# A change to a kernel

A Trainium2 kernel in raw Bass for eight cores. Each change is traced through the code before it is run; then its result is given, and at the end why.

## The inputs

From the reference program:

~~~python
D_MODEL = 1024
BATCH = 8
SEQ = 2048
DEPTH = 1
HG_HEADS = 4
HG_KEY_DIM = 128
HG_VAL_DIM = 128
HG_KEY_WIDTH = HG_HEADS * HG_KEY_DIM
HG_VAL_WIDTH = HG_HEADS * HG_VAL_DIM
HG_CHUNK = 64
ATT_GROUPS = ((128, 1), (512, 4), (2048, 16))
N_ATT_GROUPS = 3
ATT_HEADS = 8
ATT_HEAD_DIM = 64
ATT_WIDTH = ATT_HEADS * ATT_HEAD_DIM
ATT_BLOCK = 128
ALIBI_MAX = 8.0
D_FF = 2816
IN_SIZES = (HG_KEY_WIDTH, HG_KEY_WIDTH, HG_VAL_WIDTH, HG_VAL_WIDTH, N_ATT_GROUPS * 3 * ATT_WIDTH, D_MODEL, D_MODEL)
IN_COLS = sum(IN_SIZES)
EPS = 1e-6
NEG_INF = -1e30
kernel_name = "hybrid_hgrn2_dilated_alibi_macaron"
def setup_inputs(seed: int = 0) -> dict:
    key = jax.random.key(seed)
    ks = jax.random.split(key, 16)
    def nrm(k, shape, scale):
        return jax.random.normal(k, shape, jnp.float32) * scale
    return {
        "x": nrm(ks[0], (BATCH, SEQ, D_MODEL), 1.0),
        "ffn1_norm": 1.0 + nrm(ks[1], (DEPTH, D_MODEL), 0.02),
        "ffn1_w_gate_up": nrm(ks[2], (DEPTH, D_MODEL, 2 * D_FF), D_MODEL ** -0.5),
        "ffn1_w_down": nrm(ks[3], (DEPTH, D_FF, D_MODEL), D_FF ** -0.5),
        "mix_norm": 1.0 + nrm(ks[4], (DEPTH, D_MODEL), 0.02),
        "w_in": nrm(ks[5], (DEPTH, D_MODEL, IN_COLS), D_MODEL ** -0.5),
        "hg_lower_bounds": nrm(ks[6], (DEPTH + 1, HG_KEY_WIDTH), 0.1),
        "hg_out_norm": 1.0 + nrm(ks[7], (DEPTH, HG_VAL_WIDTH), 0.02),
        "w_branch_hg": nrm(ks[8], (DEPTH, HG_VAL_WIDTH, D_MODEL), HG_VAL_WIDTH ** -0.5),
        "w_branch_att": nrm(ks[9], (DEPTH, ATT_WIDTH, D_MODEL), ATT_WIDTH ** -0.5),
        "w_out": nrm(ks[10], (DEPTH, D_MODEL, D_MODEL), D_MODEL ** -0.5),
        "ffn2_norm": 1.0 + nrm(ks[11], (DEPTH, D_MODEL), 0.02),
        "ffn2_w_gate_up": nrm(ks[12], (DEPTH, D_MODEL, 2 * D_FF), D_MODEL ** -0.5),
        "ffn2_w_down": nrm(ks[13], (DEPTH, D_FF, D_MODEL), D_FF ** -0.5),
        "final_norm": 1.0 + nrm(ks[14], (D_MODEL,), 0.02),
    }
~~~

## The kernel

This version passes the check below. Parts that the changes do not touch are left out, as marked.

~~~python
import bisect
from contextlib import ExitStack
import numpy as np
import concourse.bass as bass
import concourse.mybir as mybir
from concourse.bass_utils import run_bass_kernel_spmd
F32 = mybir.dt.float32
BF16 = mybir.dt.bfloat16
AF = mybir.ActivationFunctionType
ALU = mybir.AluOpType
S = 2048
D = 1024
DFF = 2816
NJ = DFF // 128
EPS = 1e-6
NCORES = 8
ATT_GROUPS = ((128, 1), (512, 4), (2048, 16))
NEG = -30000.0
FFN_GROUPS = ((0, 1, 2, 3, 4, 5, 6), (7, 8, 9, 10, 11, 12, 13), (14, 15, 16, 17, 18, 19, 20, 21))
GMAX = 8
SEM_NS = 80.0
PE_TAIL_NS = 190.0
DMA_NS = 2000.0
DMA_BYTES_PER_NS = 300.0
class Tok:
    __slots__ = ("w", "r", "tw", "tr")
    def __init__(self):
        self.w = None
        self.r = {}
        self.tw = 0.0
        self.tr = 0.0
def toks(*shape):
    if len(shape) == 1:
        return [Tok() for _ in range(shape[0])]
    return [toks(*shape[1:]) for _ in range(shape[0])]
def flat(ts):
    out = []
    for t in ts:
        if isinstance(t, (list, tuple)):
            out.extend(flat(t))
        else:
            out.append(t)
    return out
class DSem:
    def __init__(self, h):
        self.h = h
        self.count = 0
class Stream:
    def __init__(self, name, gen, bias):
        self.name = name
        self.gen = gen
        self.bias = bias
        self.chunk = None
        self.gate = None
        self.done = False
class Prog:
    ENG = ("pe", "act", "dve", "pool", "sp")
    def __init__(self, nc, stack):
# ... lines 59 to 64 left out
        self.esem = {e: stack.enter_context(nc.semaphore("es_" + e)) for e in self.ENG}
        self.nds = 0
        self.chunk = []
        self.events = set()
        self.clk = {e: 0.0 for e in self.ENG}
        self.clk["dma"] = 0.0
    def dsem(self):
        self.nds += 1
        return DSem(self.stack.enter_context(self.nc.semaphore("ds%d" % self.nds)))
    def op(self, eng, fn, reads, writes, ns):
        self.chunk.append(("c", eng, [(fn, flat(reads), flat(writes))], ns, None))
    def dma(self, q, items, ds, nbytes):
        self.chunk.append(("d", q, [(fn, flat(r), flat(w)) for fn, r, w in items], nbytes, ds))
    def ready(self, o):
        kind, eng, items = o[0], o[1], o[2]
        t = 0.0
        for fn, reads, writes in items:
            for k in reads:
                if k.w is not None and not (eng == "pe" and k.w[0] == "E" and k.w[1] == "pe"):
                    t = max(t, k.tw)
            for k in writes:
                if k.w is not None and not (eng == "pe" and k.w[0] == "E" and k.w[1] == "pe"):
                    t = max(t, k.tw)
                t = max(t, k.tr)
        return t
    def start_of(self, chunk):
        t = self.clk[chunk[0][1]]
        for o in chunk:
            t = max(t, self.ready(o))
        return t
# ... lines 95 to 145 left out
    def wait_all(self, eng, evs):
        self.ops[eng].append(dict(waits=list(evs), fn=None, kind="w"))
# ... lines 148 to 183 left out
    def _resolve(self, ev):
        ns = self.need_sorted[ev[1]]
        return self.evval[ev[1]][ns[bisect.bisect_left(ns, ev[2])]]
# ... lines 187 to 216 left out
            def _(h):
                run("pe", h)
            @block.scalar
            def _(h):
                run("act", h)
            @block.vector
            def _(h):
                run("dve", h)
            @block.gpsimd
            def _(h):
                run("pool", h)
            @block.sync
            def _(h):
                run("sp", h)
def build_program():
    nc = bass.Bass("TRN2", target_bir_lowering=False)
    def dram(name, shape, kind="ExternalInput"):
        return nc.dram_tensor(name, list(shape), F32, kind=kind).ap()
# ... lines 235 to 246 left out
    with ExitStack() as st:
        P = Prog(nc, st)
        def sbuf(name, shape, dt):
            return st.enter_context(nc.sbuf_tensor("s_" + name, list(shape), dt))
        vecs = sbuf("vecs", [128, 48], F32)
        cstb = sbuf("cstb", [128, 640], BF16)
        ones_bf = sbuf("ones_bf", [128, 128], BF16)
# ... lines 254 to 256 left out
        sq = [sbuf("sq%d" % i, [128, 512], BF16) for i in range(2)]
        lnv = sbuf("lnv", [128, 512], F32)
        banks = [st.enter_context(nc.psum_tensor("bank%d" % i, [128, 512], F32)) for i in range(8)]
        base = -(-nc.sbuf_base // 64) * 64
        H0, X0 = base, base + 65536 + 32768
        placed = []
        def place(name, shape, dt, off, *ts):
            size = int(np.prod(shape[1:])) * (4 if dt == F32 else 2)
            assert off + size <= nc.sbuf_top, (name, off + size - nc.sbuf_top)
            h = nc.alloc_sbuf_tensor_at("s_" + name, list(shape), dt, offset=off)
            mine = flat(ts)
            for lo, hi, old in placed:
                if lo < off + size and off < hi:
                    for t in mine:
                        for o in old:
                            for key, ev in list(o.r.items()) + ([] if o.w is None else [(o.w[1] if o.w[0] == "E" else ("D", id(o.w[1])), o.w)]):
                                if key not in t.r or t.r[key][2] < ev[2]:
                                    t.r[key] = ev
                            t.tr = max(t.tr, o.tw, o.tr)
            placed.append((off, off + size, mine))
            return h
        def mm_ns(n):
            return max(n, 64) / 2.4 + 3.0
        def act_ns(n):
            return (200.0 + n) / 1.2
        def MM(out, lhsT, rhs, start, stop, reads, writes, n=512, skip=False):
            P.op("pe", lambda h: h.matmul(out, lhsT=lhsT, rhs=rhs, start=start, stop=stop, skip_group_check=skip), reads, writes, mm_ns(n))
        def TR(out, in_, ident_, reads, writes):
            P.op("pe", lambda h: h.transpose(out, in_, ident_), reads, writes, mm_ns(128))
        def ACT(out, in_, func, reads, writes, n=512, **kw):
            P.op("act", lambda h: h.activation(out=out, in_=in_, func=func, **kw), reads, writes, act_ns(n))
        def TT(eng, out, in0, in1, op, reads, writes, ns=690.0):
            P.op(eng, lambda h: h.tensor_tensor(out=out, in0=in0, in1=in1, op=op), reads, writes, ns)
        def STT(out, in0, scalar, in1, op0, op1, reads, writes, ns=720.0):
            P.op("dve", lambda h: h.scalar_tensor_tensor(out=out, in0=in0, scalar=scalar, in1=in1, op0=op0, op1=op1), reads, writes, ns)
        def TS(eng, out, in0, s1, s2, op0, op1, reads, writes, ns):
            P.op(eng, lambda h: h.tensor_scalar(out=out, in0=in0, scalar1=s1, scalar2=s2, op0=op0, op1=op1), reads, writes, ns)
        def CP(eng, out, in_, reads, writes, ns=690.0):
            P.op(eng, lambda h: h.tensor_copy(out=out, in_=in_), reads, writes, ns)
        def MS(eng, ap, val, writes, ns=300.0):
            P.op(eng, lambda h: h.memset(ap, val), (), writes, ns)
        def _dfn(out, in_):
            return lambda h: h.dma_start(out=out, in_=in_)
        def DMAG(q, items, ds, nbytes):
            P.dma(q, [(_dfn(o, i), r, w) for (o, i, r, w) in items], ds, nbytes)
        def DMA(q, out, in_, ds, nbytes, reads=(), writes=()):
            DMAG(q, [(out, in_, reads, writes)], ds, nbytes)
        hT_t = toks(8, 4)
        xn_t = toks(8, 4)
        vecs_t, cst_t, ones_t, oml_t, lbd_t, lnoml_t, lnv_t, rstd_t = toks(8)
        sq_t = toks(2)
        bt = toks(8)
# ... lines 309 to 317 left out
        def tsl(tt):
            return slice(tt * 512, (tt + 1) * 512)
        def setup():
            DMA("sp", vecs[:], vecs_d, P.dsem(), 24576, writes=[vecs_t])
            MS("dve", ones_bf[:], 1.0, [ones_t])
            TT("dve", lbd[:], vecs[:, 40:44], vecs[:, 36:40], ALU.subtract, [vecs_t], [lbd_t], 150.0)
            ACT(oml[:], lbd[:], AF.Sigmoid, [lbd_t], [oml_t], 4)
            ACT(lnoml[:], oml[:], AF.Ln, [oml_t], [lnoml_t], 4)
# ... lines 326 to 342 left out
        def norm_stream(tag, gcol, inplace, after):
            for tt in range(4):
                for c in range(8):
                    yield "h%s_%d_%d" % (tag, c, tt)
                    h_ = box["hT"]
                    ACT(sq[c % 2][:], h_[:, tt, c, :], AF.Square, [hT_t[c][tt]], [sq_t[c % 2]])
                    yield None
                    MM(banks[7][:], ones_bf[:], sq[c % 2][:], c == 0, c == 7, [sq_t[c % 2], ones_t], [bt[7]])
                    yield None
                ACT(lnv[:], banks[7][:], AF.Ln, [bt[7]], [lnv_t], scale=1.0 / D, bias=EPS)
                yield None
                ACT(banks[6][:], lnv[:], AF.Exp, [lnv_t], [bt[6]], scale=-0.5)
                yield None
                for c in range(8):
                    o_, ot = (h_[:, tt, c, :], hT_t[c][tt]) if inplace else (xnT[:, c, tsl(tt)], xn_t[c][tt])
                    STT(o_, h_[:, tt, c, :], vecs[:, gcol + c:gcol + c + 1], banks[6][:], ALU.mult, ALU.mult,
                        [hT_t[c][tt], bt[6], vecs_t], [ot], 745.0)
                    yield None
# ... lines 361 to 368 left out
        def spill(tt):
            DMA("sp", hsp_d[tt], box["hT"][:, tt, :, :].rearrange("p c t -> p (c t)"), P.dsem(), 2097152,
                reads=[hT_t[c][tt] for c in range(8)], writes=[hsp_t[tt]])
        out_ds = [P.dsem() for _ in range(8)]
        def store(tt, q):
            DMA("sp", outT_d[tt, :, q * 2048:(q + 1) * 2048], box["hT"][:, tt, q * 4:(q + 1) * 4, :].rearrange("p c t -> p (c t)"),
                out_ds[tt * 2 + q], 1048576, reads=[hT_t[c][tt] for c in range(q * 4, (q + 1) * 4)])
        ffn_box = {}
        def ffn_pre(which):
            wgu_t = toks(3)
            wgu_sb = [place("wgu%d_%d" % (which, i), [128, 2048], BF16, X0 + i * 4096, wgu_t[i]) for i in range(3)]
            ds_wgu = [P.dsem() for _ in range(3)]
            def load_wgu(j):
                DMA("pool", wgu_sb[j % 3][:], wgu_d[which][j], ds_wgu[j % 3], 1048576, writes=[wgu_t[j % 3]])
            ffn_box[which] = {"load": load_wgu, "sb": wgu_sb, "t": wgu_t}
            return ffn_box[which]
        def ffn_stream(which, xtag, htag):
            wd = wd_d[which]
            act_t, wd_t, sg_t = toks(GMAX, 4), toks(GMAX), toks(2)
            if which == 1:
                pre = ffn_pre(1)
                for j in range(3):
                    pre["load"](j)
                    yield None
            else:
                yield "pre0"
            load_wgu, wgu_sb, wgu_t = ffn_box[which]["load"], ffn_box[which]["sb"], ffn_box[which]["t"]
            sg = [place("sg%d_%d" % (which, i), [128, 512], F32, X0 + 12288 + i * 2048, sg_t[i]) for i in range(2)]
            ds_wd = P.dsem()
            cnt = {"b": 0, "d": 0}
            def gate_up(j, jj, tt):
                w = wgu_sb[j % 3]
                ts = tsl(tt)
                s_ = cnt["b"] % 2
                gb, ub = s_, 2 + s_
                cnt["b"] += 1
                for kc in range(8):
                    MM(banks[gb][:], w[:, kc * 128:(kc + 1) * 128], xnT[:, kc, ts], kc == 0, kc == 7,
                       [wgu_t[j % 3], xn_t[kc][tt]], [bt[gb]])
                yield None
                for kc in range(8):
                    MM(banks[ub][:], w[:, (8 + kc) * 128:(9 + kc) * 128], xnT[:, kc, ts], kc == 0, kc == 7,
                       [wgu_t[j % 3], xn_t[kc][tt]], [bt[ub]])
                yield None
                ACT(sg[s_][:], banks[gb][:], AF.Silu, [bt[gb]], [sg_t[s_]])
                yield None
                TT("dve", actT[:, jj, ts], sg[s_][:], banks[ub][:], ALU.mult, [sg_t[s_], bt[ub]], [act_t[jj][tt]])
                yield None
            def down(grp, m, tt):
                n = len(grp)
                db = 4 + cnt["d"] % 2
                cnt["d"] += 1
                for jj in range(n):
                    MM(banks[db][:], wd_sb[:, jj, m * 128:(m + 1) * 128], actT[:, jj, tsl(tt)], jj == 0, jj == n - 1,
                       [wd_t[jj], act_t[jj][tt]], [bt[db]])
                yield None
                h_ = box["hT"]
                STT(h_[:, tt, m, :], banks[db][:], 0.5, h_[:, tt, m, :], ALU.mult, ALU.add,
                    [bt[db], hT_t[m][tt]], [hT_t[m][tt]], 690.0)
                yield None
            if which == 1:
                yield "w_free"
            actT = place("actT%d" % which, [128, GMAX, S], BF16, X0 + 32768, act_t)
            for tt in range(4):
                yield "xn%s_%d" % (xtag, tt)
                for j in range(3):
                    yield from gate_up(j, j, tt)
            if which == 1:
                yield "w_done"
            wd_sb = place("wd%d" % which, [128, GMAX, 1024], BF16, X0 + 16384, wd_t)
            for gi, grp in enumerate(FFN_GROUPS):
                for jj, j in enumerate(grp):
# ... lines 441 to 450 left out
                if gi < 2:
# ... lines 452 to 454 left out
                    P.events.add("dn%d_%d" % (which, gi))
                else:
                    P.events.add("gu%d_done" % which)
                    for tt in range(4):
# ... lines 459 to 461 left out
            P.events.add("ffn%d_done" % which)
        ring = {}
        def hg_load():
            yield "dn0_1"
            whg_t = toks(8)
            whg_sb = place("whg", [128, 8, 2048], BF16, X0 + 65536, whg_t)
            ring["whg"] = (whg_sb, whg_t)
            for i in (0, 1, 2, 3, 4, 5, 6, 7):
                DMA("pool", whg_sb[:, i, :], whg_d[i], P.dsem(), 1048576, writes=[whg_t[i]])
                yield None
        def hg_proj():
            yield "gu0_done"
            T_t = toks(4)
            rmask_t, = toks(1)
            qg_t, kg_t, sog_t, dcs_t = toks(2), toks(2), toks(2), toks(2)
            v_t = toks(2, 4)
            T = [place("T%d" % i, [128, 512], F32, X0 + i * 2048, T_t[i]) for i in range(4)]
            qg = [place("qg%d" % i, [128, 512], BF16, X0 + 8192 + i * 1024, qg_t[i]) for i in range(2)]
            kg = [place("kg%d" % i, [128, 512], BF16, X0 + 10240 + i * 1024, kg_t[i]) for i in range(2)]
            sog = [place("sog%d" % i, [128, 512], BF16, X0 + 12288 + i * 1024, sog_t[i]) for i in range(2)]
            rmask = place("rmask", [128, 512], BF16, X0 + 14336, rmask_t)
            dcs = [place("dcs%d" % i, [128, 8], F32, X0 + 15360 + i * 32, dcs_t[i]) for i in range(2)]
            vt = [place("v%d" % i, [128, 4, 512], BF16, X0 + 98304 + i * 4096, v_t[i]) for i in range(2)]
            ring["hg"] = (qg, kg, sog, dcs, vt, qg_t, kg_t, sog_t, dcs_t, v_t)
            whg_sb, whg_t = ring["whg"]
            T1, T2, T3, T4 = T
            T1_t, T2_t, T3_t, T4_t = T_t
            MS("dve", rmask[:], 1.0, [rmask_t])
            MS("dve", rmask[:, 0:512:64], 0.0, [rmask_t])
            yield None
            B = 0
            def wcol(s_, kc, hh):
                col = kc * 512 + hh * 128
                return whg_sb[:, 2 * s_ + col // 2048, col % 2048:col % 2048 + 128], whg_t[2 * s_ + col // 2048]
            def proj(s_, hh, tt):
                for half in range(2):
                    for kc in range(half * 4, half * 4 + 4):
                        w, wt = wcol(s_, kc, hh)
                        MM(banks[B][:], w, xnT[:, kc, tsl(tt)], kc == 0, kc == 7, [wt, xn_t[kc][tt]], [bt[B]])
                    yield None
            for tt in range(4):
# ... lines 503 to 505 left out
                for i in range(4):
                    t0 = tt * 512 + i * 128
                    for half in range(2):
                        for kc in range(half * 4, half * 4 + 4):
                            wi = 4 + kc // 4
                            MM(banks[B][:], xnT[:, kc, t0:t0 + 128], whg_sb[:, wi, (kc % 4) * 512:(kc % 4 + 1) * 512], kc == 0, kc == 7,
                               [whg_t[wi], xn_t[kc][tt]], [bt[B]])
                        yield None
                    if P.clk["act"] < P.clk["dve"]:
                        ACT(vt[tt % 2][:, i, :], banks[B][:], AF.Copy, [bt[B]], [v_t[tt % 2][i]])
                    else:
                        CP("dve", vt[tt % 2][:, i, :], banks[B][:], [bt[B]], [v_t[tt % 2][i]])
                    yield None
                for hh in range(4):
                    u = tt * 4 + hh
                    b = u % 2
                    if u >= 2:
                        yield "hb_%d" % (u - 2)
                    yield from proj(1, hh, tt)
                    ACT(T1[:], banks[B][:], AF.Exp, [bt[B]], [T1_t])
                    yield None
                    ACT(T1[:], T1[:], AF.Ln, [T1_t], [T1_t], bias=1.0)
                    yield None
                    ACT(T2[:], T1[:], AF.Exp, [T1_t, lnoml_t], [T2_t], scale=-1.0, bias=lnoml[:, hh:hh + 1])
                    yield None
                    ACT(T3[:], T2[:], AF.Ln, [T2_t], [T3_t], scale=-1.0, bias=1.0)
                    yield None
                    yield from proj(0, hh, tt)
                    P.op("dve", lambda h: h.tensor_tensor_scan(out=T4[:], data0=rmask[:], data1=T3[:], initial=0.0,
                                                               op0=ALU.mult, op1=ALU.add), [rmask_t, T3_t], [T4_t], 1230.0)
                    yield None
                    ACT(T3[:], T4[:], AF.Exp, [T4_t], [T3_t])
                    yield None
                    ACT(T1[:], T4[:], AF.Exp, [T4_t], [T1_t], scale=-1.0)
                    yield None
                    TT("dve", qg[b][:], banks[B][:], T3[:], ALU.mult, [bt[B], T3_t], [qg_t[b]])
                    yield None
                    CP("dve", dcs[b][:], T3[:, 63:512:64], [T3_t], [dcs_t[b]], 200.0)
                    yield None
                    TT("pool", kg[b][:], T2[:], T1[:], ALU.mult, [T2_t, T1_t], [kg_t[b]], 1270.0)
                    yield None
                    P.events.add("hp_%d" % u)
                    yield from proj(3, hh, tt)
                    ACT(T4[:], banks[B][:], AF.Exp, [bt[B]], [T4_t], scale=-1.0)
                    yield None
                    ACT(T4[:], T4[:], AF.Ln, [T4_t], [T4_t], bias=1.0)
                    yield None
                    ACT(T4[:], T4[:], AF.Exp, [T4_t], [T4_t], scale=-1.0)
                    yield None
                    TT("dve", sog[b][:], T4[:], banks[B][:], ALU.mult, [T4_t, bt[B]], [sog_t[b]])
                    yield None
                    P.events.add("hq_%d" % u)
            P.events.add("hproj_done")
        def hg_state():
            yield "ffn0_done"
            yield "hp_0"
            kgk_t, scm_t, lnS_t = toks(3)
            lnS = place("lnS", [128, 512], F32, X0 + 22528, lnS_t)
            S_t = toks(4, 2)
            Sb_t = toks(2, 7)
            Sl_t = toks(4, 2)
            kgk = place("kgk", [128, 512], BF16, X0 + 24576, kgk_t)
            scm = place("scm", [128, 512], BF16, X0 + 25600, scm_t)
            S32 = [place("S32_%d" % i, [128, 2, 128], F32, X0 + 26624 + i * 1024, S_t[i]) for i in range(4)]
            Sb = [place("Sb%d" % i, [128, 7, 128], BF16, X0 + 30720 + i * 1792, Sb_t[i]) for i in range(2)]
            Sl = [place("Sl%d" % i, [128, 2, 128], BF16, X0 + 34304 + i * 512, Sl_t[i]) for i in range(4)]
            y_hg = place("y_hg", [128, 4, S], BF16, X0 + 38912, yhg_t)
            ring["y_hg"] = y_hg
            qg, kg, sog, dcs, vt, qg_t, kg_t, sog_t, dcs_t, v_t = ring["hg"]
            B1, B2 = 1, 2
            b1bf = banks[B1].bitcast(BF16)
            for tt in range(4):
                for hh in range(4):
                    u = tt * 4 + hh
                    b = u % 2
                    vb = tt % 2
                    hc = slice(hh * 128, (hh + 1) * 128)
                    yield "hp_%d" % u
                    for q in range(4):
                        TR(b1bf[:, q * 128:(q + 1) * 128], kg[b][:, q * 128:(q + 1) * 128], ident, [kg_t[b], cst_t], [bt[B1]])
                    yield None
                    CP("dve", kgk[:], b1bf[:, 0:512], [bt[B1]], [kgk_t], 410.0)
                    yield None
                    for q in range(4):
                        qs = slice(q * 128, (q + 1) * 128)
                        MM(banks[B2][:, qs], kg[b][:, qs], qg[b][:, qs], True, True, [kg_t[b], qg_t[b]], [bt[B2]], 128)
                    yield None
                    TT("dve", scm[:], banks[B2][:], mask4, ALU.mult, [bt[B2], cst_t], [scm_t])
                    yield None
                    for q in range(4):
                        for half in range(2):
                            hs = slice(half * 64, (half + 1) * 64)
                            MM(banks[(B1, B2)[half]][:, q * 128:(q + 1) * 128], kgk[hs, q * 128:(q + 1) * 128], vt[vb][hs, q, hc],
                               True, True, [kgk_t, v_t[vb][q]], [bt[(B1, B2)[half]]], 64)
                    yield None
                    for ci in range(8):
                        c = tt * 8 + ci
                        if c == 31:
                            continue
                        pb = (B1, B2)[ci % 2]
                        pc = banks[pb][:, (ci // 2) * 128:(ci // 2 + 1) * 128]
                        new, old = S32[hh][:, c % 2, :], S32[hh][:, (c - 1) % 2, :]
                        if c == 0:
                            CP("dve", new, pc, [bt[pb]], [S_t[hh][0]], 300.0)
                        else:
                            dt_, di = (dcs[b][:, ci - 1:ci], dcs_t[b]) if ci > 0 else (ring["dlast%d" % hh][0], ring["dlast%d" % hh][1])
                            STT(new, old, dt_, pc, ALU.mult, ALU.add, [S_t[hh][(c - 1) % 2], bt[pb], di], [S_t[hh][c % 2]], 420.0)
                        yield None
                        so, so_t = (Sb[b][:, ci, :], Sb_t[b][ci]) if ci < 7 else (Sl[hh][:, tt % 2, :], Sl_t[hh][tt % 2])
                        TS("pool", so, new, dcs[b][:, ci:ci + 1], 1.0, ALU.mult, ALU.mult, [S_t[hh][c % 2], dcs_t[b]], [so_t], 483.0)
                        yield None
                    if tt < 3:
                        if tt == 0:
                            dl_t, = toks(1)
                            dl = place("dl%d" % hh, [128, 1], F32, X0 + 15424 + hh * 32, dl_t)
                            ring["dlast%d" % hh] = (dl[:, 0:1], dl_t)
                        CP("dve", ring["dlast%d" % hh][0], dcs[b][:, 7:8], [dcs_t[b]], [ring["dlast%d" % hh][1]], 120.0)
                        yield None
                    yield "hq_%d" % u
                    for q in range(4):
                        qs = slice(q * 128, (q + 1) * 128)
                        MM(banks[B1][:, qs], vt[vb][:, q, hc], scm[:, qs], True, False, [v_t[vb][q], scm_t], [bt[B1]], 128)
                        for half in range(2):
                            ci = 2 * q + half
                            if tt == 0 and ci == 0:
                                continue
                            so, so_t = (Sb[b][:, ci - 1, :], Sb_t[b][ci - 1]) if ci > 0 else (Sl[hh][:, (tt - 1) % 2, :], Sl_t[hh][(tt - 1) % 2])
                            MM(banks[B1][:, ci * 64:(ci + 1) * 64], so, qg[b][:, ci * 64:(ci + 1) * 64], False, half == 1,
                               [so_t, qg_t[b]], [bt[B1]], 64)
                        yield None
                    ACT(scm[:], banks[B1][:], AF.Square, [bt[B1]], [scm_t])
                    yield None
                    MM(banks[B2][:], ones_bf[:], scm[:], True, True, [scm_t, ones_t], [bt[B2]])
                    yield None
                    ACT(lnS[:], banks[B2][:], AF.Ln, [bt[B2]], [lnS_t], scale=1.0 / 128, bias=EPS)
                    yield None
                    ACT(lnS[:], lnS[:], AF.Exp, [lnS_t], [lnS_t], scale=-0.5)
                    yield None
                    TT("dve", lnS[:], banks[B1][:], lnS[:], ALU.mult, [bt[B1], lnS_t], [lnS_t])
                    yield None
                    STT(y_hg[:, hh, tsl(tt)], lnS[:], vecs[:, 32 + hh:33 + hh], sog[b][:], ALU.mult, ALU.mult,
                        [lnS_t, sog_t[b], vecs_t], [yhg_t[hh][tt]], 750.0)
                    yield None
                    P.events.add("hb_%d" % u)
            P.events.add("hg_done")
        def geom(g):
            window, d = ATT_GROUPS[g]
            nb = S // (128 * d)
            units = [(r, nk) for r in range(d) for nk in range(nb)]
            nq = [256 if nk + 1 < nb else 128 for (r, nk) in units]
            groups, cur, w_ = [], [], 0
            for u in range(16):
                if w_ + nq[u] > 512:
                    groups.append(cur)
                    cur, w_ = [], 0
                cur.append(u)
                w_ += nq[u]
            groups.append(cur)
            gof, pcol = {}, {}
            for m, grp in enumerate(groups):
                off = 0
                for u in grp:
                    gof[u] = m
                    pcol[u] = (m % 4) * 512 + off
                    off += nq[u]
            return d, nb, units, nq, groups, gof, pcol
        at = {}
        def at_load():
            yield "ffn0_done"
            yield "norm1_done"
            w_t, b_t = toks(3), toks(2)
            at["w"] = [place("watt%d" % i, [128, 1024], BF16, X0 + 16384 + i * 2048, w_t[i]) for i in range(3)]
            at["b"] = [place("bias0", [128, 2, 256], F32, X0 + 106496, b_t[0]), place("bias1", [128, 2, 256], F32, X0 + 36864, b_t[1])]
            at["w_t"], at["b_t"] = w_t, b_t
            dsw, dsb = [P.dsem() for _ in range(3)], [P.dsem() for _ in range(2)]
            qR_t, kR_t, vT_t, va_t, vone_t = toks(2, 4), toks(2, 4), toks(4), toks(2, 16), toks(2)
            tmp_t, pT_t, acc_t = toks(2), toks(2, 4), toks(2)
            at["qR"] = [place("qR%d" % i, [128, S], BF16, H0 + i * 4096, qR_t[i]) for i in range(2)]
            at["kR"] = [place("kR%d" % i, [128, S], BF16, H0 + 8192 + i * 4096, kR_t[i]) for i in range(2)]
            at["va"] = [place("vaug%d" % i, [128, 16, 2, 128], BF16, H0 + 16384 + i * 8192, va_t[i], vone_t[i]) for i in range(2)]
            at["acc"] = place("acc", [128, 2, S], F32, H0 + 32768, acc_t)
            at["vT"] = place("vT", [128, S], BF16, H0 + 49152, vT_t)
            at["tmp"] = [place("tmp%d" % i, [128, 512], F32, H0 + 53248 + i * 2048, tmp_t[i]) for i in range(2)]
            at["pT"] = [place("pT%d" % i, [128, 2048], BF16, H0 + 57344 + i * 4096, pT_t[i]) for i in range(2)]
            at.update(qR_t=qR_t, kR_t=kR_t, vT_t=vT_t, va_t=va_t, vone_t=vone_t, tmp_t=tmp_t, pT_t=pT_t, acc_t=acc_t)
            for b in range(2):
                MS("dve", at["va"][b][:, :, :, 64:128], 1.0, [va_t[b], vone_t[b]], 1200.0)
                yield None
            P.events.add("at_ready")
            for k in range(12):
                hp, g = k // 3, k % 3
                if k >= 2:
                    yield "units_%d" % (k - 2)
                DMA("sp", at["b"][k % 2][:], biasT_d[hp, g].rearrange("p (a i) -> p a i", a=2), dsb[k % 2], 262144, writes=[b_t[k % 2]])
                yield None
                P.events.add("bias_%d" % k)
                for s_ in range(3):
                    if k >= 1:
                        yield "part_%d_%d" % (k - 1, s_)
                    DMA("pool", at["w"][s_][:], watt_d[hp, g, s_], dsw[s_], 524288, writes=[w_t[s_]])
                    yield None
                    P.events.add("watt_%d_%d" % (k, s_))
        def at_proj():
            yield "at_ready"
            cntb = {"n": 0}
            def nextb():
                cntb["n"] += 1
                return (3, 2)[cntb["n"] % 2] if "hg_done" in P.events and "at_projdone" not in P.events else 3
            qR, kR, va, vT = at["qR"], at["kR"], at["va"], at["vT"]
            def res_out(t, d, tt):
                L4 = 512 // d
                return t.rearrange("p (r l) -> p r l", r=d)[:, :, tt * L4:(tt + 1) * L4]
            def res_in(bank_ap, d):
                return bank_ap.rearrange("p (l r) -> p r l", r=d)
            for k in range(12):
# ... lines 721 to 726 left out
                for s_ in range(3):
# ... lines 728 to 730 left out
                    for tt in range(4):
                        B = nextb()
                        for half in range(2):
                            for kc in range(half * 4, half * 4 + 4):
                                MM(banks[B][:], w[:, kc * 128:(kc + 1) * 128], xnT[:, kc, tsl(tt)], kc == 0, kc == 7, [wt, xn_t[kc][tt]], [bt[B]])
                            yield None
                        ACT(res_out(dst[:, :], d, tt), res_in(banks[B][:, :], d), AF.Copy, [bt[B]], [dst_t[tt]], scale=sc)
                        yield None
                    P.events.add("part_%d_%d" % (k, s_))
                for u4 in range(4):
                    B = nextb()
# ... lines 742 to 745 left out
                    yield None
                    ACT(va[b][:, u4 * 4:(u4 + 1) * 4, :, 0:64], bbf[:, 0:512].rearrange("p (u a e) -> p u a e", u=4, a=2), AF.Copy,
                        [bt[B]], at["va_t"][b][u4 * 4:(u4 + 1) * 4])
                    yield None
                P.events.add("proj_%d" % k)
        def at_units():
# ... lines 752 to 755 left out
            SB = (4, 5)
            cnt = {"p": 0}
            for k in range(12):
                hp, g = k // 3, k % 3
# ... lines 760 to 763 left out
                d, nb, units, nq, groups, gof, pcol = geom(g)
                def score_pair(m):
                    grp = groups[m]
                    off = 0
                    for u in grp:
                        r, nk = units[u]
                        t0 = nk * 128 * d + r
                        c_ = u * 128
                        ktts = sorted(set([t0 // 512, (t0 + 127 * d) // 512]))
                        qtts = sorted(set(range(t0 // 512, (t0 + (nq[u] - 1) * d) // 512 + 1)))
                        for a in range(2):
                            hs = slice(a * 64, (a + 1) * 64)
                            MM(banks[SB[a]][:, off:off + nq[u]], kR[b][hs, c_:c_ + 128], qR[b][hs, c_:c_ + nq[u]], True, True,
                               [kR_t[b][t] for t in ktts] + [qR_t[b][t] for t in qtts], [bt[SB[a]]], nq[u] // 2)
                        off += nq[u]
                    yield None
                    c0 = pcol[grp[0]]
                    for a in range(2):
                        base_ = bsb[:, a, 0:1]
                        ps_ = base_.ap[0][0]
                        if d == 16:
                            parts = [(0, off, bass.AP(bsb, base_.offset, [[ps_, 128], [0, off // 128], [1, 128]]), 128)]
                        elif off == 512:
                            parts = [(0, 512, bass.AP(bsb, base_.offset, [[ps_, 128], [0, 2], [1, 256]]), 256)]
                        else:
                            parts = [(0, 256, bsb[:, a, 0:256], 0), (256, 384, bsb[:, a, 0:128], 0)]
                        for lo, hi, bap, i_ in parts:
                            o_ap, i_ap = tmp[a][:, lo:hi], banks[SB[a]][:, lo:hi]
                            if i_:
                                o_ap, i_ap = o_ap.rearrange("p (u i) -> p u i", i=i_), i_ap.rearrange("p (u i) -> p u i", i=i_)
                            TT("dve", o_ap, i_ap, bap, ALU.add, [bt[SB[a]], bst], [tmp_t[a]], (150.0 + hi - lo) / 0.96)
                        yield None
                    for a in range(2):
                        ACT(pT[a][:, c0:c0 + off], tmp[a][:, 0:off], AF.Exp, [tmp_t[a]], [pT_t[a][m % 4]], off)
                        yield None
                def pv(a, j):
                    pvb = 6 + cnt["p"] % 2
                    cnt["p"] += 1
                    if d == 16:
                        mms = [(4 * j + q4, 0, 128, q4 * 128) for q4 in range(4)]
                    else:
                        mms = [(4 * j + q4, 0, 256, q4 * 128) for q4 in range(3)] + [(4 * j + 3, 0, 128, 384)]
                        if units[4 * j][1] > 0:
                            mms.append((4 * j - 1, 128, 256, 0))
                    for x_, (u, p0, p1, o0) in enumerate(mms):
                        MM(banks[pvb][:, o0:o0 + p1 - p0], va[b][:, u, a, :], pT[a][:, pcol[u] + p0:pcol[u] + p1],
                           x_ == 0, x_ == len(mms) - 1, [va_t[b][u], vone_t[b], pT_t[a][gof[u] % 4]], [bt[pvb]], p1 - p0, True)
                    yield None
                    if d == 1:
                        if hp > 0:
                            yield "fin_%d_%d" % (hp - 1, a)
                        CP("dve", acc[:, a, j * 512:(j + 1) * 512], banks[pvb][:, :], [bt[pvb]], [acc_t[a]])
                    else:
                        if d == 4:
                            dst = acc[:, a, j:j + 4 * 511 + 1:4]
                            src = banks[pvb][:, :]
                        else:
                            dst = acc[:, a, :].rearrange("p (i r) -> p r i", r=16)[:, 4 * j:4 * j + 4, :]
                            src = banks[pvb][:, :].rearrange("p (r i) -> p r i", r=4)
                        TT("dve", dst, dst, src, ALU.add, [bt[pvb], acc_t[a]], [acc_t[a]], 1067.0)
                    yield None
                emitted = -1
                for j in range(4):
                    need = min(gof[4 * j + 3] + 1, len(groups) - 1)
                    for m in range(emitted + 1, need + 1):
                        yield from score_pair(m)
                    emitted = max(emitted, need)
                    for a in range(2):
                        yield from pv(a, j)
                P.events.add("units_%d" % k)
            P.events.add("units_done")
        def at_fin():
            yield "at_ready"
            acc, acc_t = at["acc"], at["acc_t"]
            fin_t, = toks(1)
            fin = place("fin", [128, 512], F32, X0 + 63488, fin_t)
            y01 = place("yatt01", [128, 2, S], BF16, X0 + 55296, yatt_t[0:2])
            ys = [(y01, 0), (y01, 1), None, None]
            for hp in range(4):
                yield "units_%d" % (3 * hp + 2)
                if hp == 2:
                    yield "hg_done"
                    y23 = place("yatt23", [128, 2, S], BF16, X0 + 28672, yatt_t[2:4])
                    ys[2], ys[3] = (y23, 0), (y23, 1)
                for a in range(2):
                    for tt in range(4):
                        ts = tsl(tt)
                        ACT(fin[0:64, :], acc[64:128, a, ts], AF.Ln, [acc_t[a]], [fin_t])
                        yield None
                        ACT(fin[0:64, :], fin[0:64, :], AF.Exp, [fin_t], [fin_t], scale=-1.0)
                        yield None
                        TT("dve", ys[hp][0][a * 64:(a + 1) * 64, ys[hp][1], ts], acc[0:64, a, ts], fin[0:64, :], ALU.mult,
                           [acc_t[a], fin_t], [yatt_t[hp][tt]])
                        yield None
                    P.events.add("fin_%d_%d" % (hp, a))
            ring["yatt"] = ys
            P.events.add("at_done")
        mg = {}
        def merge_part(which):
            yield ("hg_done", "m0_done")[which]
            if which == 0:
                mg["mT"] = place("mT", [128, 8, S], BF16, X0 + 65536, mT_t)
            wm_t, sA_t = toks(2), toks(2)
            wm = [place("wm%d_%d" % (which, i), [128, 1536], BF16, X0 + which * 6144 + i * 3072, wm_t[i]) for i in range(2)]
            sA = [place("sA%d_%d" % (which, i), [128, 512], F32, X0 + 12288 + i * 2048, sA_t[i]) for i in range(2)]
            ds = [P.dsem() for _ in range(2)]
            mT = mg["mT"]
            gbs, bbs = (((0, 0), (1, 1)), ((0, 1), (2, 3)))[which]
            def ysrc(c, ts):
                if which == 0:
                    return ring["y_hg"][:, c, ts], yhg_t[c]
                y, i = ring["yatt"][c]
                return y[:, i, ts], yatt_t[c]
            def load(dm):
                DMA("pool", wm[dm % 2][:], wm_d[which][dm], ds[dm % 2], 786432, writes=[wm_t[dm % 2]])
# ... lines 879 to 881 left out
            for dm in range(8):
# ... lines 883 to 886 left out
                for tt in range(4):
# ... lines 888 to 890 left out
                    gb, bb = gbs[x], bbs[x]
                    for half in range(2):
                        for kc in range(half * 4, half * 4 + 4):
                            MM(banks[gb][:], w[:, kc * 128:(kc + 1) * 128], xnT[:, kc, ts], kc == 0, kc == 7, [wt, xn_t[kc][tt]], [bt[gb]])
                        yield None
                    if which == 1 and n == 1:
                        yield "at_done"
                    for c in range(4):
                        y_, yt = ysrc(c, ts)
                        MM(banks[bb][:], w[:, (8 + c) * 128:(9 + c) * 128], y_, c == 0, c == 3, [wt, yt[tt]], [bt[bb]])
                    yield None
                    ACT(sA[x][:], banks[gb][:], AF.Tanh, [bt[gb]], [sA_t[x]], scale=0.5)
                    yield None
                    if which == 0:
                        STT(mT[:, dm, ts], sA[x][:], 1.0, banks[bb][:], ALU.add, ALU.mult, [sA_t[x], bt[bb]], [mT_t[dm][tt]])
                    else:
                        STT(sA[x][:], sA[x][:], 1.0, banks[bb][:], ALU.add, ALU.mult, [sA_t[x], bt[bb]], [sA_t[x]])
                        yield None
                        TT("dve", mT[:, dm, ts], sA[x][:], mT[:, dm, ts], ALU.add, [sA_t[x], mT_t[dm][tt]], [mT_t[dm][tt]])
                    yield None
            P.events.add("m%d_done" % which)
            if which == 1:
                P.events.add("m_done")
        def wout_load():
            yield "at_done"
            yield "hg_done"
            wo_t = toks(2)
            ring["wo"] = ([place("wo0", [128, 4096], BF16, X0 + 98304, wo_t[0]), place("wo1", [128, 4096], BF16, X0 + 20480, wo_t[1])], wo_t)
            for i in range(2):
                DMAG("pool", [(ring["wo"][0][i][:, q * 2048:(q + 1) * 2048], wo_d[i, :, q * 2048:(q + 1) * 2048], (), [wo_t[i]]) for q in range(2)],
                     P.dsem(), 2097152)
                yield None
# ... lines 923 to 932 left out
        def wout():
            yield "w_loaded"
            yield "m_done"
            P.events.add("w_free")
            wo, wo_t = ring["wo"]
            mT = mg["mT"]
            n = 0
            for tt in range(4):
                for m in range(8):
                    db = 4 + n % 2
                    n += 1
                    for dm in range(8):
                        MM(banks[db][:], wo[dm // 4][:, (dm % 4) * 1024 + m * 128:(dm % 4) * 1024 + (m + 1) * 128], mT[:, dm, tsl(tt)],
                           dm == 0, dm == 7, [wo_t[dm // 4], mT_t[dm][tt]], [bt[db]])
                        if dm == 3:
                            yield None
                    yield None
                    h_ = box["hT"]
                    STT(h_[:, tt, m, :], banks[db][:], 0.5, h_[:, tt, m, :], ALU.mult, ALU.add, [bt[db], hT_t[m][tt]], [hT_t[m][tt]], 690.0)
                    yield None
                    P.events.add("h2_%d_%d" % (m, tt))
            P.events.add("w_done")
        def ffn2_stream():
            yield "m_done"
            yield from ffn_stream(1, "2", "3")
        setup()
        P.commit(P.chunk)
        P.chunk = []
        P.schedule([
            Stream("x", load_x(), 0.0),
            Stream("n0", norm_stream("0", 0, False, None), -300.0),
            Stream("ffn0", ffn_stream(0, "0", "1"), 0.0),
            Stream("n1", norm_stream("1", 8, False, spill), -300.0),
            Stream("hgl", hg_load(), -100.0),
            Stream("hs", hg_state(), -500.0),
            Stream("hp", hg_proj(), -400.0),
            Stream("al", at_load(), -100.0),
            Stream("au", at_units(), -300.0),
            Stream("af", at_fin(), -350.0),
            Stream("ap", at_proj(), 0.0),
            Stream("m0", merge_part(0), 100.0),
            Stream("m1", merge_part(1), 0.0),
            Stream("wl", wout_load(), -100.0),
            Stream("w", wout(), 0.0),
            Stream("n2", norm_stream("2", 16, False, None), -300.0),
            Stream("ffn1", ffn2_stream(), 50.0),
            Stream("n3", norm_stream("3", 24, True, store), -300.0),
        ])
        P.wait_all("sp", [("D", d_, d_.count) for d_ in out_ds])
        P.emit()
    return nc
def _const_tables():
    cst = np.zeros((128, 640), np.float32)
    cst[:, 0:128] = np.eye(128, dtype=np.float32)
    s = np.arange(128)[:, None]
    t = np.arange(128)[None, :]
    for q in range(4):
        cst[:, 128 + q * 128:256 + q * 128] = ((s <= t) & (s // 64 == t // 64)).astype(np.float32)
    n_heads = 24
    slopes = np.exp2(-8.0 * np.arange(1, n_heads + 1, dtype=np.float32) / n_heads).astype(np.float32)
    biasT = np.zeros((4, 3, 128, 2, 256), np.float32)
    j = np.arange(128)[:, None].astype(np.float32)
    i = np.arange(128)[None, :].astype(np.float32)
    for hp in range(4):
        for g, (window, d) in enumerate(ATT_GROUPS):
            for a in range(2):
                sl = slopes[g * 8 + hp * 2 + a]
                biasT[hp, g, :, a, 0:128] = np.where(i >= j, -sl * (d * (i - j)), NEG)
                biasT[hp, g, :, a, 128:256] = np.where(i <= j, -sl * (d * (i + 128.0 - j)), NEG)
    return cst, biasT.reshape(4, 3, 128, 512)
def _prep_weights(inp):
    f = lambda a: np.ascontiguousarray(a, dtype=np.float32)
    out = {}
    for tag, kgu, kd in (("1", "ffn1_w_gate_up", "ffn1_w_down"), ("2", "ffn2_w_gate_up", "ffn2_w_down")):
        W = np.asarray(inp[kgu])[0]
# ... lines 1008 to 1036 left out
_NC_CACHE = {}
def _get_nc():
    if 0 not in _NC_CACHE:
        _NC_CACHE[0] = build_program()
    return _NC_CACHE[0]
def kernel(**inputs):
    x = np.asarray(inputs["x"], dtype=np.float32)
    shared = _prep_weights(inputs)
    nc = _get_nc()
    in_maps = []
    for b in range(NCORES):
        m = dict(shared)
        m["xT"] = np.ascontiguousarray(x[b].reshape(4, 512, 8, 128).transpose(0, 3, 2, 1).reshape(4, 128, 4096))
        in_maps.append(m)
    res = run_bass_kernel_spmd(nc, in_maps, core_ids=list(range(NCORES)))
    out = np.stack([r["outT"].reshape(4, 128, 8, 512).transpose(0, 3, 2, 1).reshape(S, D) for r in res.results], axis=0)
    return np.ascontiguousarray(out.astype(np.float32))
~~~

## The check

Each version is built for the chip and then run in the instruction-level simulator with its race detector on. The run must end, and the outputs must be finite and agree with the reference within bounds. A version can fail by a data race, a semaphore race, a deadlock, NaN or inf, wrong values, a read of memory that it has not written, or a refusal by the build. The simulator fills memory that was never written with NaN and refuses most reads of bytes that still belong to an earlier tile. The race detector takes semaphore waits and drains, with what follows from them, as order. Queue order serves between TensorE's matmuls and transposes, except in the row-tile case below; on another engine it does not order a compute instruction's write after an earlier compute instruction's read, whatever the distance. It also counts as data races, when nothing orders them, two engines on one PSUM bank and 32-partition quadrant, reads included; two matmuls from different row tiles of one tiling mode into one bank and quadrant; and two Pool instructions in which different Q7 cores both read or both write the same 16 partitions, the cores being counted from each operand's start partition. A wait on an engine's compute instruction covers its earlier compute instructions. Most reads of SBUF or PSUM bytes last written under another tensor's name are refused, padding included.

## Change 1, to the kernel above

~~~diff
--- before.py
+++ after.py
@@ -565,12 +565,14 @@
             Sb_t = toks(2, 7)
             Sl_t = toks(4, 2)
             kgk = place("kgk", [128, 512], BF16, X0 + 24576, kgk_t)
-            scm = place("scm", [128, 512], BF16, X0 + 25600, scm_t)
+            scm0 = place("scm", [128, 512], BF16, X0 + 25600, scm_t)
+            scms = [(scm0, scm_t), (sq[1], sq_t[1])]
             S32 = [place("S32_%d" % i, [128, 2, 128], F32, X0 + 26624 + i * 1024, S_t[i]) for i in range(4)]
             Sb = [place("Sb%d" % i, [128, 7, 128], BF16, X0 + 30720 + i * 1792, Sb_t[i]) for i in range(2)]
             Sl = [place("Sl%d" % i, [128, 2, 128], BF16, X0 + 34304 + i * 512, Sl_t[i]) for i in range(4)]
             y_hg = place("y_hg", [128, 4, S], BF16, X0 + 38912, yhg_t)
             ring["y_hg"] = y_hg
+            ring["hs"] = (scms, Sb, Sl, Sb_t, Sl_t, lnS, lnS_t, y_hg)
             qg, kg, sog, dcs, vt, qg_t, kg_t, sog_t, dcs_t, v_t = ring["hg"]
             B1, B2 = 1, 2
             b1bf = banks[B1].bitcast(BF16)
@@ -581,6 +583,9 @@
                     vb = tt % 2
                     hc = slice(hh * 128, (hh + 1) * 128)
                     yield "hp_%d" % u
+                    if u == 1:
+                        yield "norm1_done"
+                    scm, scm_t = scms[b]
                     for q in range(4):
                         TR(b1bf[:, q * 128:(q + 1) * 128], kg[b][:, q * 128:(q + 1) * 128], ident, [kg_t[b], cst_t], [bt[B1]])
                     yield None
@@ -621,28 +626,49 @@
                             ring["dlast%d" % hh] = (dl[:, 0:1], dl_t)
                         CP("dve", ring["dlast%d" % hh][0], dcs[b][:, 7:8], [dcs_t[b]], [ring["dlast%d" % hh][1]], 120.0)
                         yield None
-                    yield "hq_%d" % u
+                    P.events.add("hs_%d" % u)
+        def hg_out():
+            yield "norm1_done"
+            yield "hs_0"
+            o = ring["hs"]
+            scms, Sb, Sl, Sb_t, Sl_t, lnS, lnS_t, y_hg = o
+            qg, kg, sog, dcs, vt, qg_t, kg_t, sog_t, dcs_t, v_t = ring["hg"]
+            BO = 7
+            for tt in range(4):
+                for hh in range(4):
+                    u = tt * 4 + hh
+                    b = u % 2
+                    vb = tt % 2
+                    hc = slice(hh * 128, (hh + 1) * 128)
+                    yield "hs_%d" % u
+                    scm, scm_t = scms[b]
                     for q in range(4):
                         qs = slice(q * 128, (q + 1) * 128)
-                        MM(banks[B1][:, qs], vt[vb][:, q, hc], scm[:, qs], True, False, [v_t[vb][q], scm_t], [bt[B1]], 128)
+                        MM(banks[BO][:, qs], vt[vb][:, q, hc], scm[:, qs], True, False, [v_t[vb][q], scm_t], [bt[BO]], 128)
                         for half in range(2):
                             ci = 2 * q + half
                             if tt == 0 and ci == 0:
                                 continue
                             so, so_t = (Sb[b][:, ci - 1, :], Sb_t[b][ci - 1]) if ci > 0 else (Sl[hh][:, (tt - 1) % 2, :], Sl_t[hh][(tt - 1) % 2])
-                            MM(banks[B1][:, ci * 64:(ci + 1) * 64], so, qg[b][:, ci * 64:(ci + 1) * 64], False, half == 1,
-                               [so_t, qg_t[b]], [bt[B1]], 64)
-                        yield None
-                    ACT(scm[:], banks[B1][:], AF.Square, [bt[B1]], [scm_t])
-                    yield None
-                    MM(banks[B2][:], ones_bf[:], scm[:], True, True, [scm_t, ones_t], [bt[B2]])
-                    yield None
-                    ACT(lnS[:], banks[B2][:], AF.Ln, [bt[B2]], [lnS_t], scale=1.0 / 128, bias=EPS)
+                            MM(banks[BO][:, ci * 64:(ci + 1) * 64], so, qg[b][:, ci * 64:(ci + 1) * 64], False, half == 1,
+                               [so_t, qg_t[b]], [bt[BO]], 64)
+                        yield None
+                    ACT(sq[0][:], banks[BO][:], AF.Square, [bt[BO]], [sq_t[0]])
+                    yield None
+                    if P.clk["act"] < P.clk["dve"]:
+                        ACT(lnv[:], banks[BO][:], AF.Copy, [bt[BO]], [lnv_t])
+                    else:
+                        CP("dve", lnv[:], banks[BO][:], [bt[BO]], [lnv_t])
+                    yield None
+                    MM(banks[BO][:], ones_bf[:], sq[0][:], True, True, [sq_t[0], ones_t], [bt[BO]])
+                    yield None
+                    ACT(lnS[:], banks[BO][:], AF.Ln, [bt[BO]], [lnS_t], scale=1.0 / 128, bias=EPS)
                     yield None
                     ACT(lnS[:], lnS[:], AF.Exp, [lnS_t], [lnS_t], scale=-0.5)
                     yield None
-                    TT("dve", lnS[:], banks[B1][:], lnS[:], ALU.mult, [bt[B1], lnS_t], [lnS_t])
-                    yield None
+                    TT("dve", lnS[:], lnv[:], lnS[:], ALU.mult, [lnv_t, lnS_t], [lnS_t])
+                    yield None
+                    yield "hq_%d" % u
                     STT(y_hg[:, hh, tsl(tt)], lnS[:], vecs[:, 32 + hh:33 + hh], sog[b][:], ALU.mult, ALU.mult,
                         [lnS_t, sog_t[b], vecs_t], [yhg_t[hh][tt]], 750.0)
                     yield None
@@ -797,7 +823,7 @@
                         ACT(pT[a][:, c0:c0 + off], tmp[a][:, 0:off], AF.Exp, [tmp_t[a]], [pT_t[a][m % 4]], off)
                         yield None
                 def pv(a, j):
-                    pvb = 6 + cnt["p"] % 2
+                    pvb = 6 + cnt["p"] % 2 if "hg_done" in P.events else 6
                     cnt["p"] += 1
                     if d == 16:
                         mms = [(4 * j + q4, 0, 128, q4 * 128) for q4 in range(4)]
@@ -966,6 +992,7 @@
             Stream("hgl", hg_load(), -100.0),
             Stream("hs", hg_state(), -500.0),
             Stream("hp", hg_proj(), -400.0),
+            Stream("ho", hg_out(), -500.0),
             Stream("al", at_load(), -100.0),
             Stream("au", at_units(), -300.0),
             Stream("af", at_fin(), -350.0),
~~~

### Trace

1. The diff, hunk by hunk.
- Hunk 1: `scm` becomes a pair `scms`; slot 0 is the placed tile at `X0 + 25600`, slot 1 is `sq[1]` with token `sq_t[1]`. `ring["hs"]` exports `scms, Sb, Sl, lnS, y_hg` and the tokens of all but `y_hg`.
- Hunk 2: `hg_state` gates on `"norm1_done"` at u = 1 and picks `scms[b]`.
- Hunk 3: `hg_state` ends each unit with event `hs_u`. A new stream `hg_out` takes the output matmuls into bank 7, squares into `sq[0]`, copies bank 7 into `lnv`, sums into bank 7, and gates on `hq_u` before the last `STT`. The events `hb_u` and `hg_done` follow that `STT` and so move to `hg_out`.
- Hunk 4: `pv` uses bank 6 only until `hg_done`, banks 6 and 7 afterwards.
- Hunk 5: stream `ho` joins the schedule with bias -500.

2. What is unseen. `commit`, `_waits`, `schedule`, `emit` and the tail of `norm_stream` are left out. The printed `Tok` holds a last writer `w` and readers `r`, so tokens order accesses in commit order, while the string gates fix the commit order between streams. Both need checking for each shared buffer.

3. Slot 1 and the scratch tiles. `sq[0]`, `sq[1]` are `[128, 512]` BF16, the shape and dtype of `scm`; `lnv` is `[128, 512]` F32. Can `norm_stream` still be using them? Norm "1" writes `sq[c % 2]`, `banks[7]` and `lnv`. `hg_out` opens with `yield "norm1_done"`, and `hg_state` first touches `sq[1]` at u = 1, behind the same gate. The line that adds the event is left out; the printed `at_load` already gates on that name. Norm "2" gates on `h2_c_tt`, added in `wout` behind `"m_done"`, which follows `m0_done`, which follows `hg_done`. Both norms are thus committed outside the life of `hg_out`, and the same tokens `sq_t`, `lnv_t`, `bt[7]` carry the waits. The tiles keep their tensor names, so no read crosses a name.

4. Can `hg_state` overwrite `scm` or `Sb` before `hg_out` has read them? `hg_state` unit u starts at `yield "hp_%d" % u`. `hg_proj` adds `hp_u` only after `if u >= 2: yield "hb_%d" % (u - 2)`, and `hb` now comes at the end of the `hg_out` unit.
- u = 0: state writes `scms[0]`, `Sb[0]`; out 0 reads them after `hs_0`.
- u = 1: state writes `sq[1]`, `Sb[1]`, possibly beside out 0, which reads slot 0.
- u = 2: `hp_2` needs `hb_0`, so out 0 is fully committed before slot 0 is rewritten.
- u = 15: slot 1, needs `hb_13`.

State runs at most one unit ahead, and two slots cover that lead. The same gate protects `qg[b]`, `sog[b]` and `dcs[b]` in `hg_proj`.

5. `Sl`. State at (tt, hh) writes `Sl[hh][:, tt % 2, :]` at ci = 7; out at (tt, hh) reads slot `(tt - 1) % 2` at ci = 0. For tt = 1, hh = 0 (u = 4) out reads slot 0, written at u = 0. Slot 0 is rewritten at u = 8, behind `hb_6`, and out 4 precedes out 6 in its stream. At tt = 3, c = 31 is skipped and out 12 to 15 read slot 0, written at u = 8 to 11. No slot is lost or read unwritten.

6. `vt`. `vt[tt % 2]` is rewritten at tt = 2, before `yield "hb_6"` of u = 8; its last reader of tt = 0 is out unit 3. Lines 503 to 505, where a gate might stand, are left out. From printed lines: `hg_proj` reaches tt = 2 only after u = 7, which passed `hb_5`, so out 3 is committed. For tt = 3 the last reader of slot 1 is out 7, and u = 11 passed `hb_9`. The write then follows those readers through `v_t`.

7. Deadlock among the gates? out u needs `hs_u` and `hq_u`; `hs_u` needs `hp_u`; `hp_u` and `hq_u` need `hb_(u-2)`. The chain descends in u. `norm1_done` depends on the first FFN through `h1_c_tt`, not on any hg event in the printed lines. `at_units` does not gate `hg_out`. The gates form no cycle.

8. Bank 7 against `pv`. `6 + cnt["p"] % 2 if "hg_done" in P.events else 6` parses as a conditional over the whole sum, giving 6 before `hg_done`. That event is added after the last `hg_out` unit, whose bank 7 accesses are all committed under `bt[7]` by then. Before it, consecutive `pv` calls reuse bank 6: the matmuls write `[bt[pvb]]`, the `CP` or `TT` reads `[bt[pvb]]`, and one generator commits them in order, so each new group depends on the prior read. Norm "1" also uses bank 6, but `at_ready` stands behind `norm1_done` in `at_load`; the gates at the head of `at_units` are left out.

9. Accumulation in bank 7. For q = 0 a `start=True` matmul writes columns 0 to 127, then non-start matmuls add into 0 to 63 (skipped for tt = 0) and 64 to 127. q = 1 starts columns 128 to 255. The Trainium skill, "PSUM — Partial Sum Buffer", states that a first matmul clears the written-bits of the whole bank, on the quadrants it writes, but not the data, and that when two groups open together in one bank and quadrant both begin with such a matmul, the second clears the first's bits, so the first group's next matmul overwrites its partial sum. Here group q closes at `half == 1` before q + 1 starts, and no other stream writes bank 7 in between (steps 3 and 8). All operands span 128 partitions, so no row tiles are involved.

10. The new reuse of bank 7 for the norm sum. Order in the stream: `ACT` Square reads bank 7, a copy to `lnv` reads bank 7, then `MM(banks[BO][:], ones_bf[:], sq[0][:], True, True, ...)` overwrites it. The matmul lists `[bt[BO]]` as a write, and both readers list it as a read, so it depends on both. `lnv` then holds the raw output, and `TT` forms `lnv * lnS`, the same fp32 product as before. At u + 1 the write of `lnv` follows that read through `lnv_t`; the first matmul follows the `Ln` read through `bt[7]`.

11. Two engines reading bank 7 together? When `P.clk["act"] >= P.clk["dve"]` the copy is `CP("dve", lnv[:], banks[BO][:], [bt[BO]], [lnv_t])`. The same skill page states that a ScalarE read with a VectorE read on one bank and quadrant collides. The `ACT` Square writes `sq_t[0]`, the `CP` writes `lnv_t`; their only common token is `bt[7]`, read by both. The printed `ready` orders a read after a writer only, but it estimates time and does not emit waits. Elsewhere such pairs carry a data chain: in `hg_proj` the `TT` into `sog` reads `T4_t`, written by the `ACT` chain, and in the old `hg_state` the `TT` read `lnS_t`. This pair has no such chain, and this is the first pair of that kind found. Whether `_waits` or lines 309 to 317 make bank reads exclusive is not printed.

12. Is the DVE branch taken? The test runs just after the Square is committed on ScalarE, which advances `clk["act"]` to a time after the bank 7 matmuls end. ScalarE also carries eight or more activations per `hg_proj` unit. Over 16 units `clk["act"] >= clk["dve"]` is very likely met at least once. The `CP` then depends, by its printed tokens, on the last matmul and on an earlier VectorE reader of `lnv`, neither of which follows the Square.

13. Weighing. Slots, gates, accumulation and values close in steps 3 to 10. The one open fault is step 11: ScalarE and VectorE both read all four quadrants of bank 7 with no printed token between them, which the check counts as a data race. It needs the DVE branch to be chosen and no hidden exclusive handling of `bt`. The forecast is a PSUM bank conflict on bank 7 in `hg_out`.

Verdict before the run: it fails with a data race (chance of passing: 35 in 100).

### Result

The version failed with a data race.

~~~text
PsumBankConflict: PSUM bank conflict (core 0): DVE READ(bank7) and the earlier Activation READ(bank7) both use PSUM bank 7, partitions 0-31, and nothing orders them: the earlier instruction is Activation instruction #214 and engine DVE is only synchronized with Activation instructions through #211.
Prior Instruction I-10884 : ACT Activation out=[dt.bfloat16@s_sq0_set:[[512, 128], [1, 512]]] in=[dt.float32@bank7_set:[[512, 128], [1, 512]], 0, 1, 0] func=ActivationFunctionType.Square  update:S[es_act]++1
Current Instruction I-13717 : DVE TensorCopy out=[dt.float32@s_lnv_set:[[512, 128], [1, 512]]] in=[dt.float32@bank7_set:[[512, 128], [1, 512]]]  update:S[es_dve]++1
~~~

## Trying a fix

Step 11 found it: I-10884, Activation #214, is the Square; I-13717 is the `CP` into `lnv`, on DVE, synchronized only through Activation #211. The copy needs a dependency on the Square; its output token `sq_t[0]` supplies one. No other printed pair shows this slip.

~~~diff
--- before.py
+++ after.py
@@ -659,5 +659,5 @@
                         ACT(lnv[:], banks[BO][:], AF.Copy, [bt[BO]], [lnv_t])
                     else:
-                        CP("dve", lnv[:], banks[BO][:], [bt[BO]], [lnv_t])
+                        CP("dve", lnv[:], banks[BO][:], [bt[BO], sq_t[0]], [lnv_t])
                     yield None
                     MM(banks[BO][:], ones_bf[:], sq[0][:], True, True, [sq_t[0], ones_t], [bt[BO]])
~~~

The Square is the last writer of `sq_t[0]` when the copy is committed, so VectorE waits for it before reading bank 7. The sum matmul still follows both reads through `bt[7]`. The dependency points backwards in commit order, so it closes no cycle, and it needs no new tile or bank. The remaining risk is a second fault behind the first, in the left-out scheduling or in the new gates; steps 3 to 10 make that unlikely. Chance of passing: 89 in 100.

The patched version passed the check.

The run confirms that `sq_t[0]` in the reads of the `CP` orders it after the Square, and it met no second fault; the patched version was not run on a chip. The patch cures the fault. It gives up only the overlap of the two bank 7 reads, in the VectorE arm, which is what the rule forbids; the ScalarE arm, the two slots and the bank 7 stream stay as the change set them.

## Why change 1 failed

The rule that decides the case comes from the Trainium skill, "PSUM — Partial Sum Buffer": two engines on one bank and 32-partition quadrant collide, reads against reads included.

In the passing kernel the Square read `banks[B1]`, and the VectorE `TT` on that bank also listed `lnS_t`, written by the later `Exp` on ScalarE. That wait covered the Square.

On a chip, overlapping reads raise `PSUM_COLLISION`, status 1004, and mostly get wrong data (by that page).

The trace in hindsight. Step 11 decided it. Step 12 errs in one detail: in unit 0 the earlier reader of `lnv` is the ScalarE `Exp` of `norm_stream`, not a VectorE instruction; it too comes before the Square, so the conclusion stands. Steps 11 and 13 left open whether `_waits` or the left-out lines make bank reads exclusive; the message settles that this pair got no wait. Step 12 guessed from the unprinted `commit` that the DVE branch is taken; the message confirms it. Steps 3 and 8 rested on the left-out tail of `norm_stream` and head of `at_units`, and step 6 passed over left-out lines of `hg_proj`. The patched version keeps those gates, slots and bank choices and passed, so the checker found no fault there. The trace named no second fault.

To carry over. When a change adds a second reader of a PSUM bank on another engine, check that something orders the two readers wherever they share a 32-partition quadrant. In this kernel a token that one of them writes, or a chain of such tokens, does it; a bank token that both only read gave no wait here. Check both arms of a branch that picks ScalarE or VectorE at build time.
